# A change to a kernel

A Trainium2 kernel in raw Bass. Each change is traced through the code before it is run; then its result is given, and at the end why.

## The inputs

From the reference program:

~~~python
D_MODEL = 1024
BATCH = 1
SEQ = 256
DEPTH = 2
HEAD_DIM = 64
HG_HEADS = 4
HG_WIDTH = HG_HEADS * HEAD_DIM
HG_CHUNK = 64
ATT_HEADS = 8
ATT_KV_HEADS = 2
ATT_WIDTH = ATT_HEADS * HEAD_DIM
ATT_KV_WIDTH = ATT_KV_HEADS * HEAD_DIM
WINDOW = 128
ROPE_THETA = 10000.0
SG_GROUPS = 4
SG_WIDTH = SG_GROUPS * HEAD_DIM
SG_CHUNK = 128
MIX_WIDTH = HG_WIDTH + ATT_WIDTH + SG_WIDTH
IN_SPLITS = (HG_WIDTH, HG_WIDTH, HG_WIDTH, HG_WIDTH,
             ATT_WIDTH, ATT_KV_WIDTH, ATT_KV_WIDTH,
             SG_WIDTH, SG_WIDTH)
IN_WIDTH = sum(IN_SPLITS)
D_FF = 2816
PLE_DIM = 256
N_NORMS = 8
EPS = 1e-6
MASK_VALUE = -1e30
LB_FLOOR = 1e-30
N_META = 16
N_A_LAYERS = DEPTH // 2
N_B_LAYERS = DEPTH - N_A_LAYERS
CONV_W = 3
N_HEADS = 8
QK_NOPE_DIM = 128
QK_ROPE_DIM = 64
V_DIM = 128
Q_RANK = 384
KV_RANK = 256
Q_BLOCK = 128
N_GROUPS = 8
EXPERTS_PER_GROUP = 8
N_EXPERTS = N_GROUPS * EXPERTS_PER_GROUP
TOP_K_IN_GROUP = 2
D_EXPERT = 256
EXPERT_BLOCK = 128
NORM_EPS = 1e-6
def setup_inputs(seed=0):
    out = dict(first_inputs(seed))
    for name, value in second_inputs(seed + 1).items():
        if name != "x":
            out[name + "_2"] = value
    return out
def setup_inputs(seed=0):
    import zlib
    import numpy as np
    out = dict(_drawn_inputs(seed))
    spreads = {}
    factors = {'attn_sinks': 4.041,
     'norm_mix_g_2': 3.59,
     'norm_ffn_g_2': 3.805,
     'kv_norm_g_2': 8.0,
     'ckv_norm_g_2': 8.0,
     'cq_norm_g_2': 8.0,
     'final_norm_g_2': 2.827}
    for name, (base, spread) in spreads.items():
        noise = np.random.default_rng([zlib.crc32(name.encode()), seed]).standard_normal(out[name].shape)
        drawn = base * np.exp(spread * noise) if base else spread * noise
        out[name] = __import__('jax').numpy.asarray(drawn.astype(out[name].dtype))
    for name, factor in factors.items():
        out[name] = (out[name] * factor).astype(out[name].dtype)
    return out
~~~

## The kernel

This version passes the check below. Parts that the changes do not touch are left out, as marked.

~~~python
from contextlib import ExitStack
import numpy as np
import concourse.bass as bass
from concourse import mybir
F32 = mybir.dt.float32
I32 = mybir.dt.int32
ALU = mybir.AluOpType
ACT = mybir.ActivationFunctionType
AX = mybir.AxisListType
P = 128
D = 1024
KD = D // P
# ... lines 13 to 18 left out
UNIT = 6144
PART = UNIT // 3
D_FF = 2816
FF_UNITS = D_FF // 256
FT = D_FF // P
HD = 64
LN_FLOOR = float(np.log(np.float32(1e-30)))
NG = 8
NE = 64
BLK = 32
TOPK = 2
GROUP = SLOTS
MAX_BLOCKS = NE + (T2 * TOPK) // BLK
MAX_GROUPS = -(-MAX_BLOCKS // GROUP)
DE = 256
Q_RANK = 384
KV_RANK = 256
ROPE2 = 64
NH2 = 8
TWO_PI = 2.0 * np.pi
C1 = 6.28125
C2 = float(np.float32(TWO_PI - C1))
C3 = float(np.float32(TWO_PI - C1 - np.float64(np.float32(C2))))
ROUND = 1.5 * 2.0 ** 23
LEVELS = [64, 32, 16, 8, 4, 2, 1, 0]
def const_table():
    p = np.arange(P)[:, None].astype(np.float64)
    c = np.arange(P)[None, :].astype(np.float64)
    parts, at, n = [], {}, 0
    def put(name, a):
        nonlocal n
        a = np.ascontiguousarray(np.broadcast_to(a, (P, a.shape[1]))).astype(np.float32)
        at[name] = (n, a.shape[1])
        parts.append(a)
        n += a.shape[1]
    put("ident", (p == c))
    put("ones", np.ones((P, P)))
    put("minus_half", np.full((P, 8), -0.5))
    put("before", (p < c))
    neg = -1e30
    put("upto", (p <= c))
    put("window", np.concatenate([np.where(c > p, 0, neg), np.where(c <= p, 0, neg)], 1))
    key = np.arange(T2)[None, :]
    first, parts, first_n, n = parts, [], n, 0
    put("causal0", np.where(key <= META + p, 0, neg))
    put("causal1", np.where(key <= META + P + p, 0, neg))
    put("causal2", np.where(key[:, :META] <= p, 0, neg))
    put("iota", np.broadcast_to(c, (P, P)))
    put("block_starts", np.broadcast_to(BLK * (1 + np.arange(8))[None], (P, 8)))
    put("valid", np.concatenate([np.ones((P, 2)), (p < META)], 1))
    put("fold", (p % 32 == c[:, :META]))
    second, parts, second_n, n = parts, first, n, first_n
    inv = np.float32(10000.0) ** (-np.arange(32, dtype=np.float32) / np.float32(32))
    put("inv_freq", inv[None])
    put("spare", np.zeros((P, 96)))
    masks = []
    for s in LEVELS:
        if s:
            node = (p // (2 * s)) == (c // (2 * s))
            masks.append(node & (p % (2 * s) < s) & (c % (2 * s) >= s))
        else:
            masks.append(p == c)
    put("levels", np.concatenate(masks, 1))
    return np.concatenate(parts, 1), np.concatenate(second, 1), at
CONSTS, CONSTS2, CONST_AT = const_table()
NCONST = CONSTS.shape[1]
NCONST2 = CONSTS2.shape[1]
CONST_FIRST = 2 * P + 8
SECOND = ("causal0", "causal1", "causal2", "iota", "block_starts", "valid", "fold")
ROWS2 = ["norm_mix_g_2", "norm_ffn_g_2", "kv_norm_g_2", "ckv_norm_g_2", "cq_norm_g_2", "conv_w_2",
         "hgrn_lb_logits"]
def expert_parts(gate, up, down):
# ... lines 91 to 97 stand in the diff
    return np.ascontiguousarray(np.concatenate([w[:, 0:256], heads, w[:, 768:1024]], 1))
def by_partition(w, k):
    return np.ascontiguousarray(w.reshape(k, P, -1).transpose(1, 0, 2).reshape(P, -1))
def mla_parts(dkv, dq, ukv, uq):
    rope = dkv[:, KV_RANK:]
    down = np.concatenate([dkv[:, :KV_RANK], rope, rope], 1)
    heads = uq.reshape(Q_RANK, NH2, P + ROPE2)
    up = np.concatenate([x.reshape(Q_RANK, -1) for x in (heads[:, :, :P], heads[:, :, P:])], 1)
    return by_partition(down, KD), by_partition(dq, KD), by_partition(ukv, 2), by_partition(up, 3)
def rope_rows():
    inv = np.float32(10000.0) ** (-np.arange(0, ROPE2, 2, dtype=np.float32) / np.float32(ROPE2))
    ang = (np.arange(T2, dtype=np.float32)[None, :] * inv[np.arange(P) % 32][:, None]).astype(np.float32).astype(np.float64)
    sign = np.where(np.arange(P) % ROPE2 < 32, -1.0, 1.0)[:, None]
    return np.concatenate([np.cos(ang), np.sin(ang) * sign], 1).astype(np.float32)
def row_starts(shapes):
    at, n = {}, 0
    for name in ROWS2:
        at[name] = n
        n += int(np.prod(shapes[name])) // P
    return at, n
ARENA = 16128
LEVELS_AT = CONST_AT["levels"][0]
assert CONST_AT["upto"][0] == LEVELS_AT - 512
class Semaphores:
    def __init__(self, sem):
        self.const_loaded = sem("const_loaded")
        self.small_loaded = sem("small_loaded")
        self.h_loaded = sem("h_loaded")
        self.gl_ready = sem("gl_ready")
        self.h_half = sem("h_half")
        self.h_turned = sem("h_turned")
        self.xT_act = sem("xT_act")
        self.xT_vec = sem("xT_vec")
        self.h_sq = sem("h_sq")
        self.diag_ready = sem("diag_ready")
        self.r_done = sem("r_done")
        self.y_done = sem("y_done")
        self.y_sq = sem("y_sq")
        self.rows_loaded = sem("rows_loaded")
        self.pad = sem("pad")
        self.h_upd = sem("h_upd")
        self.ms_ready = sem("ms_ready")
        self.rstd_ready = sem("rstd_ready")
        self.square_done = sem("square_done")
        self.xn_ready = sem("xn_ready")
        self.xn_turned = sem("xn_turned")
        self.xT_ready = sem("xT_ready")
        self.router_loaded = sem("router_loaded")
        self.pe_step = sem("pe_step")
        self.vec_step = sem("vec_step")
        self.act_step = sem("act_step")
        self.routed = sem("routed")
        self.sums_ready = sem("sums_ready")
        self.first_ahead_loaded = sem("first_ahead_loaded")
        self.second_ahead_loaded = sem("second_ahead_loaded")
        self.rows_ready = sem("rows_ready")
        self.prod_done = sem("prod_done")
        self.prod_taken = sem("prod_taken")
        self.p1_copied = sem("p1_copied")
        self.silu_ready = sem("silu_ready")
        self.hidden_ready = sem("hidden_ready")
        self.hid_turned = sem("hid_turned")
        self.hidT_ready = sem("hidT_ready")
        self.down_ready = sem("down_ready")
        self.down_done = sem("down_done")
        self.y_parts = sem("y_parts")
        self.y_made = sem("y_made")
        self.tail_taken = sem("tail_taken")
        self.qf_done = sem("qf_done")
        self.z_done = sem("z_done")
# ... lines 168 to 242 left out
def build(nc, A, out):
    ctx = ExitStack()
    with ctx:
# ... lines 246 to 252 left out
        h = sb("h", [P, 3, D])
        xn = sb("xn", [P, 3, D])
# ... lines 255 to 260 left out
        rows = sb("rows", [P, 4, D])
# ... lines 262 to 299 left out
        def take(at, shape):
# ... lines 301 to 305 left out
            elif len(shape) == 3:
                v = v.rearrange("p (a b c) -> p a b c", a=shape[0], b=shape[1])
            elif len(shape) == 4:
# ... lines 309 to 341 left out
        sgm = take(0, [2, D])
# ... lines 343 to 346 left out
        def first_tables(pool):
# ... lines 348 to 363 left out
            for k, dst, quarter in ((k1, rope_sin, 0.0), (k2, rope_cos, np.pi / 2)):
# ... lines 365 to 372 left out
                if k is k1:
# ... lines 374 to 405 left out
        def part_of(u0, q):
            return ring[:, (u0 + q // 3) % SLOTS, PART * (q % 3):PART * (q % 3 + 1)]
        def counted(use, slot):
            return 48 * use + (16, 32, 48, 48)[slot]
        def part_arrived(engine, l, u0, q):
# ... lines 411 to 414 left out
            elif use == slot == 0 and q == 1:
                engine.wait_ge(S.first_ahead_loaded, 16)
            elif use == 0 and q == 3 and slot == 1:
# ... lines 418 to 427 left out
        def cols(name, n, first=0):
            return gT2[:, G2[name] + first:G2[name] + first + n]
        def several(name, n):
            return [[ctx.enter_context(nc.semaphore(f"moe{i}_{name}{j}")) for j in range(n)] for i in range(DEPTH)]
        slot_free = [ctx.enter_context(nc.semaphore(f"slot_free{j}")) for j in range(SLOTS)]
        gu_loaded, gu_used = several("gu_loaded", 2), several("gu_used", 2)
        HALF = KD // 2
        LAST_BANK = (6, 0, 2)
        M = [MoeSemaphores(lambda name: ctx.enter_context(nc.semaphore(f"moe{i}_{name}"))) for i in range(DEPTH)]
        cb = take(0, [2, 2, T2])
        zp = take(1088, [2, T2 + 2])
        cy = take(1636, [2, T2])
        convT = take(2180, [KD, T2])
        rb3, rb3sq = arena[:, 4400:4400 + T2], arena[:, 4672:4672 + T2]
        diag3 = take(4944, [3, P])
        strips = take(5328, [2, 512])
        conv_out_a = take(6352, [10, 512])
        conv_out_b = rowsf[:, 1024:4096].rearrange("p (k n) -> p k n", k=6)
        def conv_out(n, k):
            if n == 0:
                return conv_out_a[:, k, :]
            return conv_out_a[:, 8 + k, :] if k < 2 else conv_out_b[:, k - 2, :]
        wr = take(15552, [KD, NG + NE])
        gk = small[:, 32:40]
        earlier = arena[:, 1092:1100]
        r8 = [take(800 + 24 * i, [3, 8]) for i in range(10)]
        r1 = [arena[:, 1044 + 4 * i:1047 + 4 * i] for i in range(12)]
        e1, e2 = [take(1100 + 192 * i, [3, NE]) for i in range(2)]
        e12 = take(1100, [2, 3, NE])
        tab = take(1868, [2, 3, NE])
        rank6, slot6, over6, extra6 = [arena[:, 3280 + 6 * i:3286 + 6 * i].rearrange("p (a t) -> p a t", a=2) for i in range(4)]
        thr = take(2252, [NE, 8])
        nextra, xend, xstart, first_slot, extra_slot = [arena[:, 2764 + 64 * i:2828 + 64 * i] for i in range(5)]
        dg = arena[:, 8800:8864]
        endcol = arena[:, 3148:3149]
        cmpe = arena[:, 3152:3184]
        eid = arena[:, 3184:3280].bitcast(I32)
        ng = arena[:, 3150:3151].bitcast(I32)
        ng_last = arena[:, 3151:3152].bitcast(I32)
        pos = arena[:, 3304:3310]
        cmpk = arena[:, 3140:3148]
        ngf = arena[:, 3149:3150]
        oh1, onehot = take(3312, [3, P]), take(3696, [3, P])
        xgT = take(4400, [KD, P])
        sl = arena[:, 4080:4336]
        hid2 = arena[:, 11456:11712]
        hidT = take(5936, [2, P])
        ysb = arena[:, 6704:7728]
        weightsT = arena[:, 7728:7728 + T2]
        weights_, weights1 = take(8000, [3, P]), take(8400, [3, P])
        wgt = {i: arena[:, 8864 + 4 * i:8867 + 4 * i] for i in range(2)}
        def chunks_of(v):
            return [v[:, 512 * q:512 * q + 512] for q in range(v.shape[1] // 512)]
        ringf = ring[:, :, :].rearrange("p s w -> p (s w)")
        def ring_parts(n, j0, j1):
            return ringf[:, (GROUP * n + j0) * PART:(GROUP * n + j1) * PART]
        class Place:
            def __init__(self, *pieces):
                self.pieces = pieces
                self.chunks = [c for v in pieces for c in chunks_of(v)]
                assert len(self.chunks) == PART // 512
            def first(self, x):
                return 512 * sum(len(chunks_of(v)) for v in self.pieces[:x])
        RING = [[Place(ring_parts(n, j, j + 1)) for j in range(GROUP)] for n in range(3)]
        WHOLE = [Place(arena[:, 11712:11712 + PART]), Place(rowsf[:, 1024:1024 + PART]), Place(arena[:, 8896:8896 + PART]),
                 Place(xT[:, :, :].rearrange("p k t -> p (k t)")[:, 0:PART])]
        BITS = [Place(const[:, LEVELS_AT:LEVELS_AT + 1024], sgw[:, :, :].rearrange("p g t -> p (g t)"), arena[:, 10944:11456]),
                Place(mixed_rows[:, 0:1024], const[:, LEVELS_AT - 512:LEVELS_AT], rowsf[:, 3072:3584]),
                Place(rowsf[:, 3584:4096], arena[:, 0:512], arena[:, 5424:5936], arena[:, 6192:6704]),
                Place(arena[:, 13760:15296], arena[:, 15552:16064])]
# ... lines 498 to 504 stand in the diff
            if g >= WRITTEN[i] or q < 3:
# ... lines 506 to 511 stand in the diff
                return ALONE[i][j]
            return quad(i, g, n)[j]
        def signal_of(i, g, n):
            if g == 1:
                return (S.first_ahead_loaded, S.second_ahead_loaded, unit_loaded[0])[n]
            if g % 2 == 0 and 0 < g < WRITTEN[i]:
                return unit_loaded[n + 1]
            return (gu_loaded[i][0], gu_loaded[i][1], M[i].dn_loaded)[n]
        def loads_of(i, g, n):
            if g == 0:
                return 2
            if (g, n) == (1, 2):
                return 1 + sum(len(v.pieces) for v in ALONE[i])
            v = quad(i, g, n)
            return 1 if v in RING else sum(len(u.pieces) for u in v)
        def landed_tables():
            at = {id(unit_loaded[x]): counted(16, x) for x in range(SLOTS)}
            at.update({id(S.first_ahead_loaded): 16, id(S.second_ahead_loaded): 16})
            table = {}
            for i in range(DEPTH):
                for g in range(WRITTEN[i]):
                    for n in range(3):
                        sem = id(signal_of(i, g, n))
                        at[sem] = at.get(sem, 0) + 16 * loads_of(i, g, n)
                        table[i, g, n] = at[sem]
            ahead = [[at[id((gu_loaded[i][0], gu_loaded[i][1], M[i].dn_loaded)[n])] + 16 * (1 - WRITTEN[i]) for n in range(3)]
                     for i in range(DEPTH)]
            return table, ahead
        LANDED, SURPLUS = landed_tables()
        rope_rows_ = take(0, [2, T2])
        rsb, ksb, qsb = [arena[:, 544 + T2 * i:544 + T2 * (i + 1)] for i in range(3)]
        latsq = take(1360, [5, T2])
        ropetmp = take(2720, [2, 2, T2])
        ckvT = take(3808, [2, T2])
        cqT = take(4352, [3, T2])
        krT = arena[:, 5296:5296 + T2]
        qrT = take(5568, [NH2 // 2, T2])
        val = take(6656, [3, NH2 * P])
        diagm = take(9728, [3, P])
        knT, qnT = xT2, xT
        prob = [take(at, [2, T2]) for at in (10064, 10608, 11152, 0)]
        probT = [take(at, [2, 3, P]) for at in (544, 1312, 2720, 3488)]
        eps_ms = small[:, 192:195]
        STEPS = [(t, p) for t in range(2) for p in range(4)]
        NS = len(STEPS)
        Q = slice(META, T2)
        PROBS0, OUT0, PAIR0 = 2 * DEPTH, 2 * DEPTH, 3 * DEPTH
        def bank_set(s):
            return 2 * (s % 2 if s < 4 else (s - 2) % 3)
        def keys(t):
            return {0: (META + P, [0, 2]), 1: (T2, [0, 1, 2])}[t]
        def parts_of(i, n, e, count):
            return A["expert_parts"][i, n][:, bass.ds(e, count), :].rearrange("p e w -> p (e w)")
        def ring_load(sp, i, g, n, j0=0, j1=GROUP):
            loaded = signal_of(i, g, n)
            place = RING.index(quad(i, g, n))
            return sp.dma_start(ring_parts(place, j0, j1), parts_of(i, n, g * GROUP + j0, j1 - j0)).then_inc(loaded, 16)
        def place_load(sp, i, g, n, j, xs=None):
            place = home(i, g, n, j)
            src, loaded = parts_of(i, n, g * GROUP + j, 1), signal_of(i, g, n)
            for x in range(len(place.pieces)) if xs is None else xs:
                at, v = place.first(x), place.pieces[x]
                sp.dma_start(v, src[:, at:at + v.shape[1]]).then_inc(loaded, 16)
        def mla_weights(sp, groups):
            def load(n, dst, src, pieces):
                w = src.shape[1] // pieces
                for i in range(pieces):
                    sp.dma_start(dst[:, w * i:w * (i + 1)], src[:, w * i:w * (i + 1)]).then_inc(S_mla[n], 16)
            for half in range(2):
                sp.wait_ge(gu_used[0][half], groups * GROUP)
            load(0, ringf[:, 8192:8192 + 3072], A["mla_dkv"], 2)
# ... lines 583 to 586 left out
            load(3, ring_parts(2, 3, 4)[:, 0:1536], A["mla_uq"][:, 3072:4608], 1)
# ... lines 588 to 619 left out
        def mla_pe(pe):
# ... lines 621 to 628 left out
            uq = [ringf[:, 4096:5632], ringf[:, 5632:7168], ring_parts(2, 3, 4)[:, 0:1536]]
# ... lines 630 to 675 left out
            def q_rope(pair):
                if pair >= 2:
                    pe.wait_ge(S.mla_roped, pair - 1)
                for k in range(3):
                    last = mm(PS[:, 6 + pair % 2, Q], lhsT=uq[k][:, D + pair * P:D + (pair + 1) * P], rhs=cqT[:, k, Q],
# ... lines 681 to 692 left out
            def scores(s):
# ... lines 694 to 699 left out
                elif s == 4:
                    pe.wait_ge(S.mla_copied, MLA_ITEMS)
                elif s > 4:
# ... lines 703 to 946 left out
        def second_weights(sp, load):
            bcu = A["conv_w_in_2"][0].rearrange("(k p) f -> p k f", p=P)
            for i in range(4):
                v = ring[:, i, :].rearrange("p (s k f) -> p s k f", s=3, k=KD)
                load(16, i, [(v[:, s], bcu[:, :, s * D + 256 * i:s * D + 256 * (i + 1)]) for s in range(3)])
            w = A["conv_w_out_2"][0].rearrange("(k p) f -> p k f", p=P)
            sp.wait_ge(S.h_upd, 9)
            for a, b in ((0, 3), (3, 6), (6, 8)):
                sp.dma_start(conv_out_a[:, a:b], w[:, a:b, 0:512]).then_inc(S.final_loaded, 16)
            sp.dma_start(conv_out_a[:, 8:10], w[:, 0:2, 512:1024]).then_inc(S.final_loaded, 16)
            for a, b in ((2, 5), (5, 8)):
                sp.dma_start(conv_out_b[:, a - 2:b - 2], w[:, a:b, 512:1024]).then_inc(S.final_loaded, 16)
            groups = experts(sp, 0)
            mla_weights(sp, groups)
            experts(sp, 1)
        def experts(sp, i):
            if i == 0:
                place_load(sp, 0, 1, 0, 0)
                place_load(sp, 0, 1, 1, 3, (0,))
                place_load(sp, 0, 1, 1, 0, (0, 1))
                place_load(sp, 0, 1, 1, 1, (0, 1))
                sp.wait_ge(slot_free[0], 1)
                ring_load(sp, 0, 0, 0, 0, 3)
                sp.wait_ge(slot_free[1], 1)
                ring_load(sp, 0, 0, 0, 3, 4)
                ring_load(sp, 0, 0, 1, 0, 2)
                sp.wait_ge(slot_free[2], 1)
                ring_load(sp, 0, 0, 1, 2, 4)
                ring_load(sp, 0, 0, 2, 0, 1)
                sp.wait_ge(slot_free[3], 1)
                ring_load(sp, 0, 0, 2, 1, 4)
                sp.wait_ge(S.pe_step, 1)
                place_load(sp, 0, 1, 0, 1)
                place_load(sp, 0, 1, 0, 2)
                place_load(sp, 0, 1, 1, 0, (2,))
                place_load(sp, 0, 1, 1, 1, (2,))
                place_load(sp, 0, 1, 1, 2)
            else:
                sp.wait_ge(slot_free[2], 2)
                ring_load(sp, 1, 0, 0, 0, 2)
                sp.wait_ge(slot_free[3], 2)
                ring_load(sp, 1, 0, 0, 2, 4)
                ring_load(sp, 1, 0, 2, 3, 4)
                sp.wait_ge(S.mla_scores, NS)
                place_load(sp, 1, 1, 0, 1)
                place_load(sp, 1, 1, 1, 1, (2,))
                place_load(sp, 1, 1, 1, 2, (2,))
                sp.wait_ge(S.mla_probs_turned, NS)
                place_load(sp, 1, 1, 1, 2, (1,))
                place_load(sp, 1, 1, 1, 0, (2,))
                sp.wait_ge(S.mla_pv, NS)
                place_load(sp, 1, 1, 1, 2, (3,))
                place_load(sp, 1, 1, 0, 2)
                sp.wait_ge(slot_free[0], 2)
                ring_load(sp, 1, 0, 1, 0, 2)
                sp.wait_ge(slot_free[1], 2)
                ring_load(sp, 1, 0, 1, 2, 4)
                sp.wait_ge(S.pe_step, 5)
            place_load(sp, i, 1, 1, 3, (1,))
            place_load(sp, i, 1, 0, 3)
            def part_used(g, n):
                if n < 2:
                    sp.wait_ge(gu_used[i][n], GROUP * (g + 1))
                else:
                    sp.wait_ge(M[i].dn_used, 2 * GROUP * (g + 1))
            for q in range(5, 3 * WRITTEN[i] + 3):
                g, n = q // 3, q % 3
                before = max(p for p in range(q) if quad(i, p // 3, p % 3) is quad(i, g, n))
                part_used(before // 3, before % 3)
                if q == 5:
# ... lines 1017 to 1023 stand in the diff
                    ring_load(sp, i, g, n)
            with sp.Fori(WRITTEN[i] + 1, STATIC) as g:
                for n, loaded in enumerate((gu_loaded[i][0], gu_loaded[i][1], M[i].dn_loaded)):
                    if n < 2:
                        sp.wait_ge(gu_used[i][n], g * GROUP)
                    else:
                        sp.wait_ge(M[i].dn_used, g * 2 * GROUP)
                    sp.dma_start(ring_parts(n, 0, GROUP), parts_of(i, n, g * GROUP, GROUP)).then_inc(loaded, 16)
            sp.wait_ge(S.routed, i + 1)
            groups = sp.value_load(ng[0:1, 0:1], min_val=NE // GROUP, max_val=MAX_GROUPS)
            final = sp.value_load(ng_last[0:1, 0:1], min_val=NE // GROUP - 1, max_val=MAX_GROUPS - 1)
            def fetched(g, in_halves):
                es = [sp.value_load(eid[0:1, bass.ds(g * GROUP + j, 1)], min_val=0, max_val=NE - 1) for j in range(GROUP)]
                for half in range(2):
                    sp.wait_ge(gu_used[i][half], g * GROUP)
                    for j in range(GROUP):
                        sp.dma_start(ring_parts(half, j, j + 1), parts_of(i, half, es[j], 1)).then_inc(gu_loaded[i][half], 16)
                sp.wait_ge(M[i].dn_used, g * 2 * GROUP)
                if not in_halves:
                    for j in range(GROUP):
                        sp.dma_start(ring_parts(2, j, j + 1), parts_of(i, 2, es[j], 1)).then_inc(M[i].dn_loaded, 16)
# ... lines 1045 to 1053 stand in the diff
            return groups
        def second_pool(pool, rstd, power):
            for r in range(28, 34):
                rstd(r, 3)
            for t in range(2):
                power(34 + t, rs[:, t:t + 1], ms[:, t:t + 1], 1)
        H2_HALF = {1: 0, 2: 5, 3: 10, 4: 14}
        H2_TURNED = {0: 0, 1: 5, 2: 10, 3: 15}
        H2T_ACT = {0: 0, 1: 3, 2: 6, 3: 10}
        H2T_VEC = {0: 0, 1: 2, 2: 4, 3: 9}
        def h2_copied(b, turned_at, t, n, bank, gain):
            act = nc.scalar
            act.wait_ge(S.h2_turned, H2_TURNED[b] + turned_at)
            for k in range(4):
                last = act.activation(xT[:, 4 * n + k, xcol(t)], PS[:, bank, k * P:(k + 1) * P], ACT.Copy,
                                      scale=gain[:, 4 * n + k:4 * n + k + 1])
            last.then_inc(S.h2T_act, 1)
        def h2_square(b, half_at, t, n):
            act = nc.scalar
            if half_at is not None:
                act.wait_ge(S.h2_half, H2_HALF[b] + half_at)
            pr, c = (META, slice(0, D)) if t == 2 else (P, slice(512 * n, 512 * n + 512))
            return act.activation(xn[0:pr, t, c], h[0:pr, t, c], ACT.Square, scale=1.0 / 32, accum_out=ssq[0:pr, n, t:t + 1])
        def meta_copied(dve, b, turned_at, bank, outs):
            dve.wait_ge(S.h2_turned, H2_TURNED[b] + turned_at)
            for dst, gain in outs:
                last = nc.vector.tensor_tensor(dst[:, :, 0:META], PS[:, bank, 0:KD * META].rearrange("p (k w) -> p k w", w=META),
                                               gain.unsqueeze(2).to_broadcast([P, KD, META]), ALU.mult)
            last.then_inc(S.h2T_vec, 1)
        def last_quarter(dve, b, turned_at, gain):
            dve.wait_ge(S.h2_turned, H2_TURNED[b] + turned_at)
            nc.vector.tensor_tensor(xT[:, 4:8, xcol(1)], PS[:, 3, :].rearrange("p (k w) -> p k w", w=P),
                                    gain[:, 4:8].unsqueeze(2).to_broadcast([P, 4, P]), ALU.mult).then_inc(S.h2T_vec, 1)
        def h2_rstd(dve, b, r, awaited=True):
            dve.wait_ge(S.h2_sq, b + 1)
            nc.vector.scalar_tensor_tensor(ms[:, 0:3], ssq[:, 0, :], EPS, ssq[:, 1, :], ALU.add, ALU.add).then_inc(S.ms_ready, 1)
            if awaited:
                dve.wait_ge(S.rstd_ready, r + 1)
        def h2_turn(b, t, n, bank, half_at):
            pe = nc.tensor
            if b:
                pe.wait_ge(S.h2_half, H2_HALF[b] + half_at)
            if t == 2:
                for k in range(KD):
                    last = pe.transpose(PS[:, bank, k * META:(k + 1) * META], h[0:META, 2, k * P:(k + 1) * P], ident[0:META, 0:META])
            else:
                for k in range(4):
                    last = pe.transpose(PS[:, bank, k * P:(k + 1) * P], h[:, t, (4 * n + k) * P:(4 * n + k + 1) * P], ident)
            last.then_inc(S.h2_turned, 1)
        def meta_strips(src, w):
            for n in range(2):
                for c in range(2):
                    for j in range(4):
                        last = nc.tensor.matmul(PS[32 * j:32 * j + 32, 4 + n, :], lhsT=src[:, 2 * j + c, 0:32], rhs=w(n, 2 * j + c),
                                                start=c == 0, stop=c == 1)
                        if n == c == 1:
                            last.then_inc(S.strips_done, 1)
        def meta_fold(i, bank):
            pe = nc.tensor
            pe.wait_ge(S.const2_loaded, 32)
            pe.wait_ge(S.strips_copied, i + 1)
            for n in range(2):
                last = pe.matmul(PS[0:META, bank + n, :], lhsT=cst("fold"), rhs=strips[:, n, :], start=True, stop=True)
            last.then_inc(S.out_done, 1)
        def conv_projection(pe):
            mm = nc.tensor.matmul
            def products(t, n, ks):
                for k in ks:
                    last = mm(PS[:, 2 * t + n, :], lhsT=convT[:, k, xcol(t)], rhs=conv_out(n, k), start=k == 0, stop=k == KD - 1)
                return last
            for n in range(2):
# ... lines 1125 to 1212 left out
        def moe_act(act, i, r):
# ... lines 1214 to 1245 left out
            with act.Fori(0, WRITTEN[i]) as g:
                group(g)
            if i:
                act.dma_start(rows[:, 3, :], A["final_norm_g_2"].unsqueeze(0).to_broadcast([P, D])).then_inc(S.final_loaded, 16)
            with act.Fori(WRITTEN[i], groups) as g:
# ... lines 1251 to 1292 left out
        def moe_vec(dve, i, r):
# ... lines 1294 to 1420 left out
            def gathered(n, only=None):
                for half in range(2) if only is None else (only,):
                    ks = slice(HALF * half, HALF * half + HALF)
                    dve.wait_ge(M[i].selected, 2 * n + half + 2)
                    v_.tensor_tensor(xgT[:, ks], PS[:, half, :].rearrange("p (k w) -> p k w", w=P),
# ... lines 1426 to 1464 left out
            def group(g, is_last):
# ... lines 1466 to 1476 left out
                elif nt == 3:
# ... lines 1478 to 1491 left out
        def second_pe(pe, loaded, dense):
# ... lines 1493 to 1501 left out
            for x in range(KD):
                slot, j, b = x // 2, x % 2, x % 2
                w = ring[:, slot, :].rearrange("p (s k f) -> p s k f", s=3, k=KD)
                if j == 0:
                    loaded(16, slot)
# ... lines 1507 to 1535 left out
        def moe_pe(pe, i):
# ... lines 1537 to 1548 left out
                              start=False, stop=t == nt - 2 and a == 1, skip_group_check=True)
            last.then_inc(S.pe_step, 1)
            for t in range(nt):
                for a in range(2):
                    last = mm(PS[:, 5, 0:NE], lhsT=cst("ones"), rhs=e12[:, a, t, :], start=t == a == 0, stop=t == nt - 1 and a == 1)
            last.then_inc(S.pe_step, 1)
            warm(3)
            def select(n, ks, first=False):
                if ks[0] == 0 and not first:
                    pe.wait_ge(M[i].onehot_ready, nt - 1 + n)
                for k in ks:
                    for t in range(nt):
                        if first and k == 0:
                            pe.wait_ge(M[i].onehot_ready, t + 1)
                        w = META if t == 2 else P
                        bank, at = (7 * (k // 2), k % 2) if first else (k // HALF, k % HALF)
                        last = mm(PS[:, bank, at * P:(at + 1) * P], lhsT=xn[0:w, t, k * P:(k + 1) * P],
                                  rhs=onehot[0:w, t, :], start=t == 0, stop=t == nt - 1)
                    if k % HALF == HALF - 1 or first and k == 1:
                        last.then_inc(M[i].selected, 1)
            LOW, HIGH = range(HALF), range(HALF, KD)
            pe.wait_ge(S.xn2_ready, i + 1)
            select(1, LOW, True)
            def combine(n, t, bank=6, adds=None):
                w = META if t == 2 else P
                if bank == 6:
                    pe.wait_ge(M[i].added, nt * n + (t if adds is None else adds) + 1)
                for c in range(2):
                    if t == 0:
                        pe.wait_ge(M[i].y_copied, 2 * n + c + 1)
                    last = mm(PS[0:w, bank + c, :], lhsT=weightsT[:, P * t:P * t + w], rhs=ysb[:, c * 512:(c + 1) * 512],
                              start=True, stop=True)
                last.then_inc(M[i].combined, 1)
            def hidden_turn(g):
                pe.wait_ge(M[i].hidden, g + 2)
                for f in range(2):
                    last = nc.tensor.transpose(PS[:, 3, f * P:(f + 1) * P], hid2[:, f * P:(f + 1) * P], ident)
                pe.wait_ge(M[i].weights_ready, g + 1)
                for t in range(nt):
                    w = META if t == 2 else P
                    last = nc.tensor.transpose(PS[:, 4, P * t:P * t + w], weights_[0:w, t, :], ident[0:w, 0:w])
                last.then_inc(M[i].hid_turned, 1)
            def arrived(g, n, static, listed):
                if static is not None:
                    pe.wait_ge(signal_of(i, static, n), LANDED[i, static, n])
                    return
                loaded = (gu_loaded[i][0], gu_loaded[i][1], M[i].dn_loaded)[n]
                if listed:
                    pe.wait_ge(loaded, g * 64)
                else:
                    pe.wait_ge(loaded, g * 16 + max(SURPLUS[i][n], 0))
            def gate_up(g, half, static=None, listed=False):
                pe.wait_ge(M[i].xgT_ready, 1 if static == half == 0 else 2 * g + half + 2)
                arrived(g, half, static, listed)
                for k in (LOW, HIGH)[half]:
                    if static == 0 and k == HALF // 2:
                        pe.wait_ge(M[i].xgT_ready, 2)
                    for j in range(GROUP):
                        w = (RING[half][j] if static is None else home(i, static, half, j)).chunks
                        last = mm(PS[BLK * j:BLK * (j + 1), 2, :], lhsT=xgT[:, k, j * BLK:(j + 1) * BLK],
                                  rhs=w[k % HALF], start=k == 0, stop=k == KD - 1)
                        if k % HALF == HALF - 1:
                            last.then_inc(gu_used[i][half], 1)
            def down(g, static=None, ns=range(2), is_last=False, listed=False):
                if ns[0] == 0:
                    pe.wait_ge(M[i].hidT_ready, g + 1)
                    arrived(g, 2, static, listed)
                for n in ns:
                    if is_last and n:
                        pe.wait_ge(S_mla[3], 16 * HALVES_LOADS[i])
                    for f in range(2):
# ... lines 1620 to 1626 stand in the diff
                gate_up(0, 0, 0)
                select(1, HIGH[:1])
                pe.wait_ge(S.vec_step, 4 * i + 4)
                mm(PS[:, 7, 0:32], lhsT=cst("ones")[0:NE, :], rhs=cmpe[0:NE, :], start=True, stop=True).then_inc(S.pe_step, 1)
                select(1, HIGH[1:])
                gate_up(0, 1, 0)
                select(2, LOW)
                hidden_turn(0)
                select(2, HIGH[:1])
                down(0, 0)
                select(2, HIGH[1:])
            def rest(g, static=None, listed=False):
                combine(g, 0)
                combine(g, 1, 0)
                if nt == 3:
                    combine(g, 2, 6, 1)
                hidden_turn(g)
                pe.wait_ge(M[i].added, nt * g + 3)
                select(g + 2, LOW[:1])
                down(g, static, listed=listed)
                select(g + 2, LOW[1:])
                select(g + 2, HIGH)
            def written_out(g):
                gate_up(g, 0, g)
                gate_up(g, 1, g)
                rest(g, g)
            def group(g, listed):
                gate_up(g, 0, listed=listed)
                gate_up(g, 1, listed=listed)
                rest(g, listed=listed)
            def last_group(g):
                gate_up(g, 0, listed=True)
                combine(g, 0)
                pe.wait_ge(M[i].xgT_ready, 2 * g + 3)
                combine(g, 1, 0)
                gate_up(g, 1, listed=True)
                if nt == 3:
                    combine(g, 2, 6, 1)
                hidden_turn(g)
                def weighted(c, tiles):
                    for t in tiles:
                        w = META if t == 2 else P
                        mm(PS[0:w, LAST_BANK[t] + c, :], lhsT=weightsT[:, P * t:P * t + w], rhs=ysb[:, c * 512:(c + 1) * 512],
                           start=True, stop=True).then_inc(M[i].combined, 1)
                down(g, ns=(0,), is_last=True, listed=True)
                pe.wait_ge(M[i].added, nt * g + nt + 1)
                pe.wait_ge(M[i].y_copied, 2 * g + 3)
                weighted(0, range(nt - 1))
                down(g, ns=(1,), is_last=True, listed=True)
                weighted(0, (nt - 1,))
                pe.wait_ge(M[i].y_copied, 2 * g + 4)
                weighted(1, range(nt))
            pe.sem_inc(M[i].combined, nt)
            first_group()
            for g in range(1, WRITTEN[i]):
                written_out(g)
            for n in range(3):
                if SURPLUS[i][n] < 0:
                    pe.sem_inc((gu_loaded[i][0], gu_loaded[i][1], M[i].dn_loaded)[n], -SURPLUS[i][n])
            with pe.Fori(WRITTEN[i], STATIC) as g:
                group(g, False)
            for n in range(3):
                pe.sem_inc((gu_loaded[i][0], gu_loaded[i][1], M[i].dn_loaded)[n], (64 - 16) * (STATIC - 1) - max(SURPLUS[i][n], 0))
            pe.wait_ge(S.routed, i + 1)
            groups = pe.value_load(ng[0:1, 0:1], min_val=NE // GROUP, max_val=MAX_GROUPS)
            final = pe.value_load(ng_last[0:1, 0:1], min_val=NE // GROUP - 1, max_val=MAX_GROUPS - 1)
            with pe.Fori(STATIC, final) as g:
                group(g, True)
            last_group(final)
        @block.sync
        def _(sp):
# ... lines 1698 to 1731 left out
            for l in range(DEPTH):
# ... lines 1733 to 1744 left out
                load(USES * l + U_PLE // SLOTS, s, [
                    (ring[:, s, 0:D], proj[:, 0, :]), (ring[:, s, D:2 * D], proj[:, 1, :]),
                    (ring[:, s, 2 * D:2 * D + 512].rearrange("p (t d) -> p t d", t=2),
# ... lines 1748 to 1758 left out
        def _(pool):
# ... lines 1760 to 1767 left out
            for l in range(DEPTH):
# ... lines 1769 to 1772 left out
                for i in range(4):
                    nc_.dma_start(rows[:, i, :], A["norm_gains"][bass.ds(l, 1), 2 * i + 1, :].to_broadcast([P, D])).then_inc(S.rows_loaded, 16)
# ... lines 1775 to 1992 left out
        def _(dve):
            v_ = nc.vector
            settle = dve.drain
            def rstd(r, n, width, sums=None, sq=None):
                dve.wait_ge(S.square_done, (r - POWS * DEPTH + 2 * DEPTH if sq is None else sq) + 1)
                if sums is not None:
# ... lines 1999 to 2002 left out
            def post(l, i, n0, factor, src, made=None):
                b = 4 * l + i
                def half(v, u):
                    return v[:, u // 2, 512 * (u % 2):512 * (u % 2) + 512]
                def gained(u):
                    if made is None:
# ... lines 2009 to 2012 left out
                    v_.scalar_tensor_tensor(half(xn, u), src(u), factor, rows[:, i, 512 * (u % 2):512 * (u % 2) + 512],
# ... lines 2014 to 2018 left out
                def updated(t):
                    settle()
                    dve.wait_ge(S.rstd_ready, POWS * l + n0 + t + 1)
                    for u in (2 * t, 2 * t + 1):
                        v_.scalar_tensor_tensor(half(h, u), half(xn, u), rsy[:, t:t + 1], half(h, u),
# ... lines 2024 to 2029 left out
                if made is None:
# ... lines 2031 to 2142 left out
            def ffn_post(l, i, n0, m):
                b = 4 * l + i
                def half(v, u):
                    return v[:, u // 2, 512 * (u % 2):512 * (u % 2) + 512]
                def gained(u):
                    v_.scalar_tensor_tensor(tail_gained[u], half(xn, u), 0.5, rows[:, i, 512 * (u % 2):512 * (u % 2) + 512],
# ... lines 2149 to 2153 left out
                def updated(t):
                    settle()
                    dve.wait_ge(S.rstd_ready, POWS * l + n0 + t + 1)
                    for u in (2 * t, 2 * t + 1):
                        v_.scalar_tensor_tensor(half(h, u), tail_gained[u], rsy[:, t:t + 1], half(h, u),
# ... lines 2159 to 2162 left out
                v_.tensor_tensor(half(xn, 0), PS[:, 0, :], tail_p1, ALU.add).then_inc(S.y_made, 1)
# ... lines 2164 to 2170 left out
                v_.tensor_tensor(half(xn, 1), PS[:, 1, :], tail_u4, ALU.add).then_inc(S.y_made, 1)
# ... lines 2172 to 2179 left out
                v_.tensor_tensor(half(xn, 3), PS[:, 2, :], tail_u3, ALU.add).then_inc(S.y_made, 1)
                dve.wait_ge(S.y_parts, 6 * m + 6)
                v_.tensor_tensor(half(xn, 2), PS[:, 6, :], tail_u3, ALU.add).then_inc(S.y_made, 1)
# ... lines 2183 to 2356 left out
            def ple(l):
# ... lines 2358 to 2360 left out
                def half(u):
                    return sgm[:, u // 2, 512 * (u % 2):512 * (u % 2) + 512]
                def made(u):
                    dve.wait_ge(S.gate_ready, 4 * l + u + 1)
                    v_.tensor_tensor(half(u), half(u), PS[:, 4 + u, :], ALU.mult).then_inc(S.ple_ready, 1)
                post(l, 3, 12, 1.0, half, made)
# ... lines 2367 to 2400 left out
        def _(pe):
# ... lines 2402 to 2420 left out
            def loaded(use, slot):
                pe.wait_ge(unit_loaded[slot], counted(use, slot))
            def ffn(l, m, u0, q):
# ... lines 2424 to 2426 left out
                def product(out, a, b, slot=None):
                    for k in range(4):
                        last = mm(out, lhsT=a[:, k, :], rhs=b[:, 256 * k:256 * (k + 1)], start=k == 0, stop=k == 3)
                        if k == 0 and slot is not None:
# ... lines 2431 to 2441 left out
                def unit(u):
# ... lines 2443 to 2447 left out
                    done = emptied(2 * u - 2) if emptied(2 * u - 2) is not None else emptied(2 * u - 1)
# ... lines 2449 to 2524 left out
                for d in range(1, FF_UNITS - 2):
# ... lines 2526 to 2528 left out
                    if done is not None and d - 1 not in KEPT:
# ... lines 2530 to 2551 left out
                for d in KEPT:
                    last = down(d, 7)
                    done = emptied(2 * FF_UNITS + d)
                    if done is not None:
# ... lines 2556 to 2566 left out
            def first_values(l, q, n):
                u = U_IN + 1
                if n == 0:
                    loaded(USES * l + u // SLOTS, u % SLOTS)
# ... lines 2571 to 2576 left out
            def mixer(l):
                QF, AKV, AQ, HH, SU = range(U_IN, U_IN + 5)
                def arrived(u):
                    loaded(USES * l + u // SLOTS, u % SLOTS)
# ... lines 2581 to 2762 left out
            def p_turn(l):
                slot = U_PLE % SLOTS
                loaded(USES * l + U_PLE // SLOTS, slot)
                pv = ring[:, slot, 2 * D:2 * D + 512].rearrange("p (t d) -> p t d", t=2)
# ... lines 2767 to 2770 left out
            def project(l, t):
# ... lines 2772 to 2774 left out
                w = slot_w(slot, 2, D)
# ... lines 2776 to 2782 left out
            def ple(l):
                for i in range(2):
                    u = U_PLE + 1 + i
                    loaded(USES * l + u // SLOTS, u % SLOTS)
# ... lines 2787 to 2817 left out
            second_pe(pe, loaded, dense)
def kernel(**inputs):
# ... lines 2820 to 2832 left out
    out = nc.dram_tensor("out", (1, SEQ, D), F32, kind="ExternalOutput").ap()
# ... lines 2834 to 2836 left out
~~~

## The check

Each version is built for the chip and then run in the instruction-level simulator with its race detector on. The run must end, and the outputs must be finite and agree with the reference within bounds. A version can fail by a data race, a semaphore race, a deadlock, NaN or inf, wrong values, a read of memory that it has not written, or a refusal by the build. The simulator fills memory that was never written with NaN and refuses most reads of bytes that still belong to an earlier tile. The race detector takes semaphore waits and drains, with what follows from them, as order. Queue order serves between TensorE's matmuls and transposes, except in the row-tile case below; on another engine it does not order a compute instruction's write after an earlier compute instruction's read, whatever the distance. It also counts as data races, when nothing orders them, two engines on one PSUM bank and 32-partition quadrant, reads included; two matmuls from different row tiles of one tiling mode into one bank and quadrant; and two Pool instructions in which different Q7 cores both read or both write the same 16 partitions, the cores being counted from each operand's start partition. A wait on an engine's compute instruction covers its earlier compute instructions. Most reads of SBUF or PSUM bytes last written under another tensor's name are refused, padding included.

## Change 1, to the kernel above

~~~diff
--- before.py
+++ after.py
@@ -91,7 +91,7 @@
     layers, experts = gate.shape[:2]
     gu = np.stack([w.reshape(layers, experts, P, 2, 4, 256) for w in (gate, up)], 5)
     gu = gu.transpose(0, 1, 3, 2, 4, 5, 6).reshape(layers, experts, 2, P, PART)
-    dn = down.reshape(layers, experts, 2, P, D).transpose(0, 1, 3, 2, 4).reshape(layers, experts, 1, P, PART)
+    dn = down.reshape(layers, experts, 2, P, 2, 512).transpose(0, 1, 3, 4, 2, 5).reshape(layers, experts, 1, P, PART)
     return np.ascontiguousarray(np.concatenate([gu, dn], 2).transpose(0, 2, 3, 1, 4))
 def w_out_rows(w):
     heads = w[:, 256:768].reshape(DEPTH, 2, 4, HD, D).transpose(0, 2, 1, 3, 4).reshape(DEPTH, 512, D)
@@ -498,7 +498,7 @@
         META_ROWS = Place(h[:, 2, :], xn[:, 2, :])
         ROUTING = Place(arena[:, 576:576 + PART])
         ALONE = [[ROUTING], [META_ROWS, ROUTING]]
-        WRITTEN = (7, 3)
+        WRITTEN = (6, 3)
         STATIC = NE // GROUP - 2
         def quad(i, g, n):
             q = 3 * g + n
@@ -506,6 +506,8 @@
                 return RING[n]
             if q < 5:
                 return (WHOLE, BITS)[q - 3]
+            if i == 0 and q >= 9:
+                return BITS if q == 9 else (RING + [WHOLE])[(q - 10) % 4]
             return (RING + [WHOLE])[(q - 5) % 4]
         def home(i, g, n, j):
             if (g, n) == (1, 2) and j < len(ALONE[i]):
@@ -1017,7 +1019,7 @@
                     ring_load(sp, i, 1, 2, len(ALONE[i]), GROUP)
                     sp.wait_ge(S.routed, i + 1)
                     place_load(sp, i, 1, 2, len(ALONE[i]) - 1)
-                elif quad(i, g, n) is WHOLE:
+                elif quad(i, g, n) not in RING:
                     for j in range(GROUP):
                         place_load(sp, i, g, n, j)
                 else:
@@ -1045,9 +1047,8 @@
                     return
                 for n, loaded in ((0, M[i].dn_loaded), (1, S_mla[3])):
                     for j in range(GROUP):
-                        to = ring_parts(2, j, j + 1).rearrange("p (f n) -> p f n", f=2)
-                        from_ = parts_of(i, 2, es[j], 1).rearrange("p (f n) -> p f n", f=2)
-                        sp.dma_start(to[:, :, 512 * n:512 * n + 512], from_[:, :, 512 * n:512 * n + 512]).then_inc(loaded, 16)
+                        half = parts_of(i, 2, es[j], 1)[:, 1024 * n:1024 * (n + 1)]
+                        sp.dma_start(ring_parts(2, j, j + 1)[:, 1024 * n:1024 * (n + 1)], half).then_inc(loaded, 16)
             with sp.Fori(STATIC, final) as g:
                 fetched(g, False)
             fetched(final, True)
@@ -1620,7 +1621,7 @@
                         for j in range(GROUP):
                             w = (RING[2][j] if static is None else home(i, static, 2, j)).chunks
                             last = mm(PS[BLK * j:BLK * (j + 1), 4 + n, :], lhsT=hidT[:, f, j * BLK:(j + 1) * BLK],
-                                      rhs=w[2 * f + n], start=f == 0, stop=f == 1)
+                                      rhs=w[2 * n + f], start=f == 0, stop=f == 1)
                             if f == 1:
                                 last.then_inc(M[i].dn_used, 1)
             def first_group():
~~~

### Trace

1. The hunks, in order.
 - `expert_parts`: the down part of each row goes from order (f, 1024 columns) to order (n, f, 512).
 - `WRITTEN` goes from `(7, 3)` to `(6, 3)`. It feeds `quad`, `signal_of`, `landed_tables`, the SP loops, the PE loops and the ScalarE loops.
 - `quad`: for layer 0, q = 9 becomes `BITS`, and q ≥ 10 cycles through RING[0], RING[1], RING[2], WHOLE.
 - SP: `elif quad(i, g, n) not in RING` replaces `is WHOLE`.
 - `fetched`: each down half of the last group is a contiguous 1024-column slice, on `dn_loaded` and `S_mla[3]`.
 - PE `down`: `rhs=w[2 * n + f]` replaces `w[2 * f + n]`.

2. Layout. `down.reshape(layers, experts, 2, P, 2, 512).transpose(0, 1, 3, 4, 2, 5)` has axes (layer, expert, p, n, f, c). The offset inside PART is n·1024 + f·512 + c, so 512-wide chunk 2n + f holds rows of f and columns of n. `w[2 * n + f]` reads that. The result still has 2048 columns, so the concatenation with `gu` keeps its shape. Half n of the last group is columns 1024n to 1024n + 1024, which are chunks 2n and 2n + 1, exactly those that `down(g, ns=(n,))` reads. There are still four DMAs per half, so `S_mla[3]` and `dn_loaded` keep their counts. Closed.

3. Places for layer 0. GROUP is 4: the 24576-element ring is three places of four 2048-column parts. STATIC = 64/4 − 2 = 14. With q = 3g + n:
 - q 0–2 RING[0..2]; q3 WHOLE; q4 BITS; q5 RING[0]; q6 RING[1]; q7 RING[2]; q8 WHOLE.
 - q9 BITS; q10 RING[0]; q11 RING[1]; q12 RING[2]; q13 WHOLE; q14 RING[0]; q15 RING[1]; q16 RING[2]; q17 WHOLE.
 - g = 6 has g ≥ WRITTEN, so q18, q19, q20 are RING[0], RING[1], RING[2].
 The loop `range(5, 3 * WRITTEN[i] + 3)` covers q = 5 to 20, and `Fori(WRITTEN[i] + 1, STATIC)` starts at g = 7. No group is skipped or loaded twice.

4. Is a place overwritten while in use? `before` is the latest earlier q with the same place.
 - q9: before is q4, (1,1), so the wait is `gu_used[0][1]` ≥ 8, after the matmuls that read BITS.
 - q10 waits on q5; q14 on q10; q17 on q13; q18 on q14, (4,2): `dn_used` ≥ 2·4·5 = 40.
 - q19 waits on q15, (5,0): `gu_used[0][0]` ≥ 24. q20 waits on q16, (5,1): `gu_used[0][1]` ≥ 24.
 The reuse itself is ordered. BITS is now held until group 3's gate matmuls. Whether another load (the rope rows at arena 0:544, for instance) claims those pieces earlier stands in lines left out. The list test `not in RING` sends q9 to `place_load`, whose pieces sum to 2048 each. Closed as far as printed.

5. Counts. On `gu_loaded[0][0]`: g = 0 adds 32; g = 3 (BITS, 3+3+3+2 = 11 pieces) adds 176; g = 5 (RING) adds 16. `LANDED[0,5,0]` = 224. `ahead` is 224 + 16·(1 − 6) = 144, and group 6 waits for 6·16 + 144 = 240 = 224 + 16.
 On `gu_loaded[0][1]`: 32 + 16 + 16 = 64, `ahead` −16, so PE adds 16, and group 6 waits for 96 = 64 + 16 + 16.
 On `dn_loaded`: 32 + 16 + 64 = 112, `ahead` 32; group 6 waits for 128 = 112 + 16. The totals agree, so no hang comes from them.

6. Which semaphore does each group use? `signal_of` gives g = 1 the ahead semaphores, and `g % 2 == 0 and 0 < g < WRITTEN[i]` gives `unit_loaded[n + 1]`. With WRITTEN 6 this covers g = 2 and 4. Groups 0, 3, 5 take `gu_loaded`/`dn_loaded`. Group 6 fails `g < 6` and also takes `gu_loaded`/`dn_loaded`. With 7, group 6 was on `unit_loaded`, and the next user after group 5 was group 7. Now groups 5 and 6, neighbours, share semaphores. Can their loads be in flight together?

7. Take n = 0. SP issues q15, (5,0), after `part_used(3, 2)`: `dn_used` ≥ 32. It issues q18, (6,0), after `part_used(4, 2)`: `dn_used` ≥ 40. Both end in `.then_inc(loaded, 16)` on `gu_loaded[0][0]`. The 40th `dn_used` increment comes from `down(4, ...)` inside `rest(4, 4)`. PE only later runs `gate_up(5, 0, 5)`, whose `arrived` is `pe.wait_ge(signal_of(i, static, n), LANDED[i, static, n])`, that is ≥ 224. SP's intervening waits are for q16 (q12, group 4 n 0) and q17 (q13, group 4 n 1), both earlier than group 5's wait. Nothing makes SP wait for q15's landing before q18 goes out.

8. Does SP queue order save it? The Trainium skill's page on DMA says two DMAs in flight that share a semaphore are unsafe: the later one's early engine completions can fill the count before the earlier one has landed, and completion is not FIFO per issuing engine. At the wait for 224, the value before q15 is 208. Fifteen increments of q15 plus one of q18 also make 224, while a sixteenth of the q15 rows is still stale in RING[1]. So the wait can be met by different increments.

9. The other two parts.
 - n = 1: q19 is issued after `gu_used[0][0]` ≥ 24, which `gate_up(5, 0)` reaches; `gate_up(5, 1)` has not yet waited for q16 on `gu_loaded[0][1]` ≥ 64. Same fault.
 - n = 2: q20 is issued after `gu_used[0][1]` ≥ 24; `down(5, 5)` waits for q17 on `dn_loaded` ≥ 112 only afterwards. Same fault.

10. Control: was such overlap open with 7? There q21, (7,0), reuses q17, (5,2), so it waits for `dn_used` ≥ 48, after all of group 5's arrival waits. For layer 1 with 3, group 2 is on `unit_loaded` and group 3 on `gu_loaded`; group 3's q9 reuses q5, (1,2), after group 0's waits. Between g = 3 and g = 5 now, q15 waits for q11, (3,2), after group 3's gate waits; q16 and q17 come later on SP still, and q17's `dn_loaded` wait for (3,2) has passed too. Only the odd-to-6 step breaks the alternation.

11. The layout work and the counts hold. The shortened written-out run ends on an odd group, so group 6's loads share group 5's semaphores with no order against its waits. This holds on every schedule as a missing order, for all three parts. The data hazard, PE reading RING[1] early, is its consequence, but the wait itself is the first thing at fault. The forecast is a semaphore race at group 5 of the first MoE layer.

Verdict before the run: it fails with a semaphore race (chance of passing: 7 in 100).

### Result

The version failed with a semaphore race.

~~~text
SemaphoreRace: PE (I-9840) waits for semaphore $222 moe0_gu_loaded0 >= 240, which can be met by SP (I-400) (incremented it to 240) and also by SP (I-409) (incremented it to 256): on hardware the wait may pass after either.
~~~

## Trying a fix

Step 7 found it: I-400 is q15, group 5's gate load, and I-409, nine SP instructions later, is q18, group 6's. BITS has 12 pieces, not step 5's 11, so group 5 waits for 32 + 192 + 16 = 240; q18 makes 256.

~~~diff
--- before.py
+++ after.py
@@ -517,5 +517,5 @@
             if g == 1:
                 return (S.first_ahead_loaded, S.second_ahead_loaded, unit_loaded[0])[n]
-            if g % 2 == 0 and 0 < g < WRITTEN[i]:
+            if g % 2 != WRITTEN[i] % 2 and 0 < g < WRITTEN[i]:
                 return unit_loaded[n + 1]
             return (gu_loaded[i][0], gu_loaded[i][1], M[i].dn_loaded)[n]
~~~

Groups 3 and 5 of layer 0 move to `unit_loaded`; 0, 2, 4 and 6 share `gu_loaded` and `dn_loaded`. Each load's reuse wait then follows the earlier wait on its semaphore. Layer 1 is unchanged. `landed_tables` recounts: surpluses become -16, 32 and 32, so group 6 waits for 96, 128 and 128, each 16 above its base. The remaining risk is a left-out load claiming BITS before group 3 has used it. Chance of passing: 77 in 100.

The patched version passed the check.

The pass confirms that group 6's loads can no longer meet group 5's waits; it does not prove each hunk alone, and the patched version was not run on a chip. The parity test cures the fault: in both layers the last written-out group takes `unit_loaded`, so its loads and the next group's are counted apart. It adds no wait on SP and gives up no part of the change. The forecast's open risk over `BITS` did not show.

## Why change 1 failed

The rule is that, where PE's wait counts an earlier load but not a later one on the same completion semaphore, the later one must be issued after that wait or after the earlier one has landed. It comes from the wait for at least a count: where both are DMAs' increments, one that it did not count must be ordered after the wait, or after those that it did count, and two DMAs issued one after the other give neither.

Before the change, the even test put group 6 on `unit_loaded`, and group 7, the next on group 5's semaphores, was loaded only after all of group 5's waits.

A chip could meet the fault: the Trainium skill's DMA page reports stale data when two DMAs in flight share a semaphore.

The trace in hindsight. Steps 6 to 8 decided it, and the verdict was right.

Step 5 is false: "3+3+3+2 = 11 pieces". The third `BITS` place has four pieces, so the sum is 12 and group 3 adds 192, not 176. "`LANDED[0,5,0]` = 224" should be 240, the `ahead` value 160 rather than 144, and group 6's wait 256 rather than 240.

Step 7 repeats "≥ 224" (240). In step 8 "208" should be 224, and the wait and total of 224 should be 240.

Step 6 gives group 1 the ahead semaphores; its down part is on `unit_loaded[0]`, which does not touch the argument.

Step 9's same fault on the other two semaphores follows from the code, but the failing run stopped at the first; in the patched version all three pairs are apart. Step 4 left the earlier use of `BITS` pieces to unprinted lines; the patched version keeps that placing, and the check accepts it.

To carry over. When a constant that decides which groups alternate between completion semaphores changes, check at the new boundary that each next load on a semaphore is issued only after the consumer's wait for the previous one, or after the previous one has landed.
